# A change to a kernel

A Trainium2 kernel in Tile. Each change is traced through the code before it is run; then its result is given, and at the end why.

## The inputs

From the reference program:

~~~python
D_MODEL = 1024
BATCH = 1
SEQ = 512
DEPTH = 1
PLE_DIM = 256
MIX_WIDTH = D_MODEL
ATTN_WIDTH = MIX_WIDTH // 2
SGU_WIDTH = MIX_WIDTH - ATTN_WIDTH
HEAD_DIM = 64
N_ATTN_HEADS = ATTN_WIDTH // HEAD_DIM
N_SGU_GROUPS = 4
SGU_GROUP_DIM = SGU_WIDTH // N_SGU_GROUPS
SGU_CHUNK = 128
DILATION_PAIRS = ((128, 1), (512, 4), (2048, 16))
QBLK = 128
D_FF = ((8 * D_MODEL + 3 * 256 - 1) // (3 * 256)) * 256
PROJ_COLS = 3 * ATTN_WIDTH + 2 * SGU_WIDTH
EPS = 1e-6
NEG = -1e30
DEPTH_2 = 2
N_MIXERS = 2
N_A_LAYERS = (DEPTH_2 + 1) // 2
N_B_LAYERS = DEPTH_2 // 2
Q_BLOCK = 128
SB_HEADS = 16
SB_HEAD_DIM = D_MODEL // SB_HEADS
DSA_HEADS = 16
DSA_LATENT = 128
DSA_V_DIM = D_MODEL // DSA_HEADS
IDX_HEADS = 8
IDX_DIM = 64
TOPK_MAX = 256
DSA_IN = DSA_HEADS * DSA_LATENT + DSA_LATENT + IDX_HEADS * IDX_DIM + IDX_DIM + IDX_HEADS
NUM_BUCKETS = 32
MAX_DISTANCE = 128
FFN_DIM = 2816
CONV_W = 3
RMS_EPS = 1e-6
NEG_2 = -1e30
_drawn_inputs = setup_inputs
def setup_inputs(seed=0):
    out = dict(first_inputs(seed))
    for name, value in second_inputs(seed + 1).items():
        if name != "x":
            out[name + "_2"] = value
    return out
def setup_inputs(seed=0):
    import zlib
    import numpy as np
    out = dict(_drawn_inputs(seed))
    spreads = {}
    factors = {'sgu_ln_g': 3.478,
     'sgu_ln_b': 6.822,
     'b_pe_gate': 8.0,
     'ada_b_2': 6.372,
     'norm_mix_2': 6.356,
     'norm_ffn_2': 4.896,
     'dsa_q_norm_2': 8.0,
     'dsa_k_norm_2': 8.0,
     'rel_bias_2': 5.067,
     'ffn_conv_b_2': 8.0}
    for name, (base, spread) in spreads.items():
        noise = np.random.default_rng([zlib.crc32(name.encode()), seed]).standard_normal(out[name].shape)
        drawn = base * np.exp(spread * noise) if base else spread * noise
        out[name] = __import__('jax').numpy.asarray(drawn.astype(out[name].dtype))
    for name, factor in factors.items():
        out[name] = (out[name] * factor).astype(out[name].dtype)
    return out
~~~

## The kernel

This version passes the check below. Parts that the changes do not touch are left out, as marked.

~~~python
# ... lines 1 to 3 stand in the diff
import concourse.tile as tile
from concourse import mybir
F32 = mybir.dt.float32
F32R = mybir.dt.float32r
BF16 = mybir.dt.bfloat16
AF = mybir.ActivationFunctionType
ALU = mybir.AluOpType
PSUM = bass.MemoryType.PSUM
P = 128
S = 512
NB = S // P
D = 1024
KD = D // P
DFF = 2816
KF = DFF // P
EPS = 1e-6
NEG = -1e30
SENT = -3.0e38
# ... lines 22 to 28 stand in the diff
    ("ln_pre_mix", 8), ("sgu_ln_g", 1), ("attn_out_norm", 4), ("sgu_out_norm", 4),
    ("ln_post_mix", 8), ("ln_pre_ffn", 8), ("ln_post_ffn", 8), ("b_pe_gate", 8),
    ("norm_mix0", 8), ("norm_mix1", 8), ("norm_ffn0", 8), ("norm_ffn1", 8),
    ("dsa_q_norm", 1), ("dsa_k_norm", 1),
# ... lines 33 to 37 left out
def t5_buckets():
    out = []
    for n in range(S):
        if n < 16:
            out.append(n)
        else:
            v = 16 + int(math.log(n / 16) / math.log(128 / 16) * 16)
            out.append(min(v, 31))
    return out
class K:
# ... lines 48 to 52 left out
    def t(self, pool, shape, dt=F32, tag="t", bufs=None):
        self.n += 1
        return pool.tile(list(shape), dt, name=f"{tag}_{self.n}", tag=tag, bufs=bufs)
# ... lines 56 to 64 left out
    def matmul(self, *args, **kw):
        self.queue(self.nc.tensor.matmul(*args, **kw))
    def transpose(self, *args):
        self.queue(self.nc.tensor.transpose(*args))
    def unit(self, src, widths=(512, 512), eng=None):
# ... lines 70 to 74 left out
        for w in widths:
            hi = self.t(self.wp, [P, 512], F32R, "whi", bufs=7)
            lo = self.t(self.wp, [P, 512], F32R, "wlo", bufs=7)
# ... lines 78 to 82 left out
    def mm3(self, out, wh, wl, xh, xl, start, stop):
        mm = self.matmul
        mm(out, wl, xh, start=start, stop=False)
        mm(out, wh, xh, start=False, stop=False)
        mm(out, wh, xl, start=False, stop=stop)
    def units(self, srcs):
        nc = self.nc
        raws, out = [], [[] for _ in srcs]
        for src in srcs:
            raws.append(self.t(self.wp, [P, UNIT], F32, "raw", bufs=4))
            nc.sync.dma_start(raws[-1], src)
        for j in range(2):
            for raw, o in zip(raws, out):
                hi = self.t(self.wp, [P, 512], F32R, "whi", bufs=7)
                lo = self.t(self.wp, [P, 512], F32R, "wlo", bufs=7)
# ... lines 98 to 103 left out
        for _ in self.slab_steps(pss, parts, xs, m, per, ks, n):
            pass
    def slab_steps(self, pss, parts, xs, m=P, per=4, ks=None, n=None):
        n = n or len(xs)
        pause = False
        for k in range(n) if ks is None else ks:
            xh, xl = xs[k]
            s = slice(k % per * m, k % per * m + m)
            for ps, w in zip(pss, parts):
                if pause:
                    yield
                pause = True
                hi, lo = w[k // per]
                self.mm3(ps, hi[:, s], lo[:, s], xh, xl, k == 0, k == n - 1)
    def tokmajor(self, pss, srcs, xs):
        for _ in self.tok_steps(pss, srcs, xs):
            pass
    def tok_steps(self, pss, srcs, xs):
        w = []
        for k in range(KD):
# ... lines 124 to 126 left out
            hi, lo = w[k % 2]
            for tb in range(NB):
                ts = slice(tb * P, (tb + 1) * P)
                self.mm3(pss[tb], xh[:, ts], xl[:, ts], hi, lo, k == 0, k == KD - 1)
                if (k, tb) != (KD - 1, NB - 1):
                    yield
    def bank(self, tag):
        return self.t(self.pp, [P, S], F32, tag, bufs=BANKS[tag])
    def any_ps(self):
        self.turn = (self.turn + 1) % 5
        return self.bank("sc" if self.turn > 2 else "mm")
    def mm_ps(self):
        return self.bank("mm")
# ... lines 140 to 146 stand in the diff
        if acc is None:
            return self.square(src, self.t(pool or self.sp, [P, S], F32, tag, bufs=1))
        (eng or self.nc.gpsimd).tensor_add(acc, acc, self.square(src))
        return acc
    def square(self, src, out=None):
        sq = self.t(self.sp, [P, S], F32, "sq", bufs=2) if out is None else out
        self.nc.scalar.activation(sq, src, AF.Square)
        return sq
    def rsqrt(self, x, tag="rc", bufs=3, scale=1.0, pool=None):
        nc = self.nc
        n = x.shape[-1]
        i = self.t(self.sp, [P, 16], mybir.dt.int32, "rsi", bufs=2)[:, :n]
        nc.vector.tensor_single_scalar(i, x.bitcast(mybir.dt.int32), 1, op=ALU.logical_shift_right)
        nc.vector.tensor_scalar(i, i, -1.0, float(0x5F3759DF), op0=ALU.mult, op1=ALU.add)
        y = i.bitcast(F32)
        t = self.t(self.sp, [P, 16], F32, "rst", bufs=2)[:, :n]
        for k in range(3):
            z = self.t(pool or self.sp, [P, n], F32, tag, bufs=bufs) if k == 2 else y
            nc.vector.tensor_mul(t, y, y)
            nc.vector.scalar_tensor_tensor(t, t, -0.5, x, op0=ALU.mult, op1=ALU.mult)
            nc.vector.scalar_tensor_tensor(z, t, 1.5, y, op0=ALU.add, op1=ALU.mult)
        if scale != 1.0:
            nc.vector.tensor_scalar(z, z, scale, None, op0=ALU.mult)
        return z
    def stats(self, src, ones, out=None):
        rc = self.norm_cols(src, ones)
        return rc, self.norm_rows(rc, out)
    def norm_cols(self, src, ones):
        nc = self.nc
        pc = self.tr_ps()
        for tb in range(NB):
            self.matmul(pc[:, tb:tb + 1], src[:, tb * P:(tb + 1) * P], ones[:, 0:1], start=True, stop=True)
        ms = self.t(self.sp, [P, NB], F32, "ms", bufs=2)
        nc.vector.tensor_scalar(ms, pc[:, :NB], EPS, None, op0=ALU.add)
        rc = self.t(self.sp, [P, NB], F32, "rc", bufs=3)
        nc.gpsimd.tensor_tensor(rc, ms, self.mhalf[:, :NB], op=ALU.pow)
        return rc
    def norm_rows(self, rc, out=None):
        nc = self.nc
        pb = self.tr_ps()
        for tb in range(NB):
            self.matmul(pb[:, tb * P:(tb + 1) * P], rc[:, tb:tb + 1].to_broadcast([P, P]),
                             self.ident, start=True, stop=True)
        if out == "psum":
            return pb
        if out == "bc":
            R = self.t(self.cp, [P, D], F32, "bc", bufs=1)[:, :S]
        else:
            R = self.t(self.sp, [P, S], F32, "R", bufs=1) if out is None else out
        nc.vector.tensor_copy(R, pb)
        return R
    def split(self, src, i, kind="h", pool=None):
        pool = pool or self.xp
        hi = self.t(pool, [P, S], F32R, f"{kind}h{i}", bufs=1)
        lo = self.t(pool, [P, S], F32R, f"{kind}l{i}", bufs=1)
        self.nc.scalar.copy(hi, src)
        self.nc.vector.tensor_sub(lo, src, hi.bitcast(F32))
        return hi, lo
    def split_scaled(self, src, col, i, kind="h", pool=None):
        pool = pool or self.xp
        tags = (f"hl{2 * i}", f"hl{2 * i + 1}") if kind == "hl" else (f"{kind}h{i}", f"{kind}l{i}")
        hi, lo = (self.t(pool, [P, S], F32R, tag, bufs=1) for tag in tags)
        self.nc.scalar.activation(hi, src, AF.Copy, scale=col)
        self.nc.vector.scalar_tensor_tensor(lo, src, col, hi.bitcast(F32), op0=ALU.mult, op1=ALU.subtract)
        return hi, lo
    def col(self, name, i=0):
        c = COLS[name] + i
        return self.consts[:, c:c + 1]
    def build(self):
        tc, nc, a = self.tc, self.nc, self.a
        with ExitStack() as ctx:
            cp = ctx.enter_context(tc.tile_pool(name="const", bufs=1))
            self.wp = ctx.enter_context(tc.tile_pool(name="w", bufs=1))
            self.xp = ctx.enter_context(tc.tile_pool(name="x", bufs=1))
            self.sp = ctx.enter_context(tc.tile_pool(name="small", bufs=1))
            self.dp = ctx.enter_context(tc.tile_pool(name="dram", bufs=1, space=bass.MemoryType.DRAM))
            self.pp = ctx.enter_context(tc.tile_pool(name="banks", bufs=1, space=PSUM))
# ... lines 224 to 242 left out
            row = self.t(cp, [P, D], F32, "bc", bufs=1)[:1]
# ... lines 244 to 251 left out
            X, M, R = self.mixer_a(X)
# ... lines 253 to 273 left out
    def mixer_a(self, X):
        tc, nc, a = self.tc, self.nc, self.a
        xs = []
        def take(k):
            if k:
                nc.sync.dma_start(X[k], a["x"][:, k])
            xs.append(self.split_scaled(X[k], self.col("ln_pre_mix", k), k))
            return xs[k]
        with ExitStack() as ctx:
            mp = ctx.enter_context(tc.tile_pool(name="mixa", bufs=1))
# ... lines 284 to 289 left out
            for k in range(KD):
                acc = self.add_square(acc, X[k])
            rc0, R0 = self.stats(acc, self.ones1k)
            pv = self.four()
# ... lines 294 to 301 stand in the diff
            nc.gpsimd.affine_select(wmT, wmT, pattern=[[0, 4], [1, P]], compare_op=ALU.is_ge, fill=0.0,
                                    base=0, channel_multiplier=-1)
            bsr = self.t(pm2, [1, 512], F32, "bsr")
# ... lines 305 to 310 left out
            for tb in range(NB):
                z = self.t(pm2, [P, 512], F32, f"z{tb}")
                nc.scalar.activation(z, pz[tb], AF.Gelu_apprx_tanh, scale=rc0[:, tb:tb + 1])
                for g in range(4):
                    st = self.t(pm2, [P, 6], F32, "bnst", bufs=4)
                    nc.vector.bn_stats(st, z[:, g * P:(g + 1) * P])
                    nc.vector.bn_aggr(mv[:, tb * 4 + g, :], st)
                zt.append(z)
# ... lines 319 to 322 left out
            for g in range(4):
                gs = slice(g * P, (g + 1) * P)
# ... lines 325 to 327 left out
            nc.scalar.copy(RB, pr.rearrange("p (g i) -> p g i", g=4))
            for tb in range(NB):
                for g in range(4):
                    gs, c = slice(g * P, (g + 1) * P), tb * 4 + g
                    nc.vector.tensor_scalar(zt[tb][:, gs], zt[tb][:, gs], mv[:, c, 0:1], lnr2[:, c:c + 1],
                                            op0=ALU.subtract, op1=ALU.mult)
            sacc, ms = None, [None] * 8
            for g in range(4):
                pu = self.mm_ps()
# ... lines 337 to 341 left out
                for tb in range(NB):
                    self.matmul(pmx[:, tb * P:(tb + 1) * P], zt[tb][:, g * P:(g + 1) * P], wmT[:, g, :],
                                     start=True, stop=True)
                m = self.t(pm2, [P, S], F32, "m", bufs=2)
                nc.vector.scalar_tensor_tensor(m.rearrange("p (b i) -> p b i", b=NB),
                                               pmx.rearrange("p (b i) -> p b i", b=NB), self.col("sgu_ln_g"),
                                               RB[:, g:g + 1, :].to_broadcast([P, NB, P]), op0=ALU.mult, op1=ALU.add)
                nc.vector.tensor_mul(u, u, m)
                ms[4 + g] = self.split_scaled(u, self.col("sgu_out_norm", g), 4 + g, "m", mp)
                sacc = self.add_square(sacc, u, mp, "sacc")
            dist, base = self.dilated_bias(pm2, mp)
            gctx.close()
# ... lines 354 to 360 stand in the diff
                if j == 0:
                    self.stack_q(qs[i % 2], ps, -0.125, R0)
                else:
# ... lines 364 to 370 stand in the diff
                ps = self.sc_ps()
                self.stacked(ps, qs[h // 2 % 2], ks[h // 2], h % 2, qb)
                sb = self.t(at, [P, S], F32, "sb", bufs=2)
                nm = self.t(at, [P, 1], F32, "nm", bufs=3)
# ... lines 375 to 388 stand in the diff
                for j in (1, 0):
                    yield from project(1, j)
                    yield
                rc = self.norm_cols(sacc, self.ones512)
                for i in (2, 3):
                    for j in (1, 0):
                        yield from project(i, j)
                        if i == 2 and j == 1:
                            Rs = self.norm_rows(rc, self.t(mp, [P, S], F32, "sacc", bufs=1))
                        yield
                for n in range(8):
                    ps = self.mm_ps()
                    yield from self.slab_steps([ps], [self.unit(a["w_out"][n][:, 512:], (512,))], ms[4:])
                    m = self.t(self.xp, [P, S], F32, f"hh{n}", bufs=1)
                    nc.vector.tensor_mul(m, ps, Rs)
                    M.append(m)
                    yield
# ... lines 406 to 412 stand in the diff
                pss.append(self.mm_ps())
                self.slabs(pss[-1:], [self.unit(a["w_out"][n][:, :512], (512,))], ms[:4])
                if n == 0:
                    rc = self.norm_cols(aacc, self.ones512)
                if n == 1:
                    Ra = self.norm_rows(rc, self.t(mp, [P, S], F32, "sacc", bufs=1))
            for n in range(8):
                if n < 3:
                    ps = pss[n]
                else:
                    ps = self.mm_ps()
                    self.slabs([ps], [self.unit(a["w_out"][n][:, :512], (512,))], ms[:4])
                m = self.t(at, [P, S], F32, "sb", bufs=2)
                nc.vector.tensor_mul(m, ps, Ra)
                nc.vector.tensor_add(M[n], M[n], m)
                macc = self.add_square(macc, M[n], eng=nc.vector if n == 7 else None)
                if n:
                    nc.scalar.mul(M[n - 1], M[n - 1], self.col("ln_post_mix", n - 1))
# ... lines 431 to 457 stand in the diff
            pass
        self.order(False)
    def stack_q(self, out, src, scale, R=None):
        nc = self.nc
        if R is not None:
            f = self.t(self.sp, [P, S], F32, "sq", bufs=2)
            nc.vector.scalar_tensor_tensor(f, src, scale, R, op0=ALU.mult, op1=ALU.mult)
            src, scale = f, 1.0
        for h in range(2):
            hs, other = slice(h * 64, h * 64 + 64), slice(64 - h * 64, 128 - h * 64)
            nc.scalar.activation(out[hs, h, :], src[hs], AF.Copy, scale=scale)
            nc.vector.scalar_tensor_tensor(out[other, h, :], src[hs], scale, out[hs, h, :].bitcast(F32),
                                           op0=ALU.mult, op1=ALU.subtract)
    def stack_k(self, pool, src, R=None):
        nc = self.nc
        k = self.t(pool, [P, 2, 2, S], F32R, "k", bufs=2)
        if R is not None:
            f = self.t(self.sp, [P, S], F32, "sq", bufs=2)
            nc.vector.tensor_mul(f, src, R)
            src = f
        for h in range(2):
            hs, other = slice(h * 64, h * 64 + 64), slice(64 - h * 64, 128 - h * 64)
            nc.scalar.copy(k[hs, h, 0, :], src[hs])
            nc.vector.tensor_sub(k[hs, h, 1, :], src[hs], k[hs, h, 0, :].bitcast(F32))
            nc.sync.dma_start(k[other, h].bitcast(F32), k[hs, h].bitcast(F32))
        return k
    def stacked(self, ps, q, k, h, qb, stop=True):
# ... lines 485 to 490 left out
    def dilated_bias(self, pool, keep):
# ... lines 492 to 507 left out
        nc.vector.tensor_scalar(base, cnt, 0.0, 1e30, op0=ALU.is_equal, op1=ALU.mult)
        for c in (2, 3):
            nc.vector.tensor_scalar(t2, cnt, float(c), -math.log(c), op0=ALU.is_equal, op1=ALU.mult)
            nc.vector.tensor_add(base, base, t2)
        nc.gpsimd.affine_select(base, base, pattern=[[-1, S]], compare_op=ALU.is_ge, fill=1e30,
                                base=S - P, channel_multiplier=1)
# ... lines 514 to 545 stand in the diff
        with tc.tile_pool(name="ffn", bufs=1) as fp:
            ps = self.four()
            w = self.units([a["w_gate_up"][i] for i in range(4)])
            for k in range(KD):
                self.post(X, M, R, k)
                xs.append(self.split_scaled(X[k], self.col("ln_pre_ffn", k), k))
            self.slabs(ps, w, xs)
            for k in range(KD):
                acc = self.add_square(acc, X[k])
            _, R = self.stats(acc, self.ones1k)
            self.ada = (step for l in range(2) for step in self.ada_steps(l))
            hs = []
            for n in range(KF):
                if n > 1:
                    for j in range(2):
                        ps.append(self.any_ps())
# ... lines 562 to 573 left out
            for k in range(2):
                e = self.t(self.sp, [P, S], F32, "sq", bufs=2)
                nc.scalar.dma_start(e, a["p"][:, k])
                hi = self.t(fp, [P, S], F32R, "g", bufs=2)
                lo = self.t(fp, [P, S], F32R, "u", bufs=2)
# ... lines 579 to 588 left out
            _, R = self.stats(macc, self.ones1k, out="psum")
            E = []
            for n in range(8):
# ... lines 592 to 594 left out
                hi, lo = w[n % 4 // 2]
# ... lines 596 to 622 left out
        ps = self.any_ps()
# ... lines 624 to 631 left out
        for _ in range(n):
# ... lines 633 to 635 left out
        for i, (src, row, out) in enumerate(jobs):
# ... lines 637 to 641 left out
    def ada_steps(self, l):
# ... lines 643 to 655 left out
        for _ in range(3):
            yield
        pt = self.tr_ps()
# ... lines 659 to 681 left out
    def enter(self, X, b, ws):
# ... lines 683 to 685 left out
        self.slabs(pss, w, self.xd, ks=range(0, 2))
        rc = self.norm_cols(self.acc, self.ones1k)
        self.slabs(pss, w, self.xd, ks=range(2, 3))
        R = self.norm_rows(rc)
        self.slabs(pss, w, self.xd, ks=range(3, KD))
# ... lines 691 to 698 left out
        def operand(pool, tag):
            xs = []
            for k in range(KD):
                hi = self.t(self.xp, [P, S], F32R, f"hh{k}", bufs=1)
                lo = self.t(self.xp, [P, S], F32R, f"hl{k}", bufs=1)
# ... lines 704 to 711 left out
    def project(self, X, src, ms, l, gate, b):
# ... lines 713 to 717 left out
                yield from self.slab_steps(state["ps"], state["w"], ms, ks=[j], n=KD)
                yield
            state["k"] = k
        def early():
            yield from start(KD - 2)
            state["ps"].append(self.sc_ps())
            state["w"].append(self.unit(src[3]))
            yield from self.slab_steps(state["ps"][3:], state["w"][3:], ms, ks=range(KD - 2), n=KD)
            yield
            yield from start(KD - 1)
        def rest():
            self.begin()
            ps, w = state["ps"], state["w"]
            self.slabs(ps, w, ms, ks=range(state["k"], KD))
            for n in range(KD):
                if not ps:
                    ps = [self.mm_ps()]
                    self.slabs(ps, [self.unit(src[n])], ms)
                self.residual(X, n, ps.pop(0), l, gate, b)
        return early, rest
    def mixer_sb(self, X):
        tc, nc, a = self.tc, self.nc, self.a
        with tc.tile_pool(name="sb", bufs=1) as mp:
# ... lines 741 to 743 left out
            nc.vector.tensor_copy(identb, self.ident)
            dmask = self.t(mp, [P, S], F32, "keep", bufs=2)[:, :P]
            nc.vector.memset(dmask, 0.0)
            nc.gpsimd.affine_select(dmask, dmask, pattern=[[-1, P]], compare_op=ALU.is_gt, fill=NEG, base=0, channel_multiplier=1)
            dmaskb = self.t(mp, [P, P], BF16, "dmaskb")
# ... lines 749 to 755 stand in the diff
                    self.stack_q(qs[i % 2], src, 0.125)
                else:
                    ks[i] = self.stack_k(mp, src)
            xs = operand(mp, lambda k: f"mh{k}" if k < 6 else f"ml{k - 6}")
            for i in range(2):
                for j in range(2):
                    take(i, j, slab(2 * i + j))
# ... lines 763 to 769 stand in the diff
                ps = self.sc_ps()
                self.stacked(ps, qs[h // 2 % 2], ks[h // 2], h % 2, qb, False)
# ... lines 772 to 797 stand in the diff
                        pq = self.mm_ps()
                        yield from self.slab_steps([pq], [self.unit(w[8 + 2 * i + j])], xs)
                        take(i, j, pq)
                        yield
                yield from early()
# ... lines 803 to 809 stand in the diff
        with tc.tile_pool(name="ffn", bufs=1) as fp:
            w = a["ffn_w_up"][l]
            cc = self.t(fp, [P, 4, 44], F32, "conv")
# ... lines 813 to 815 left out
            hs = []
            for n in range(KF):
                ys = []
                for j in range(2):
# ... lines 820 to 828 left out
                    nc.scalar.activation(y, ps, AF.Identity, bias=cc[:, 3, f:f + 1], scale=tap[2])
                    for d in (1, 2):
                        nc.vector.scalar_tensor_tensor(y[:, d:], ps[:, :S - d], tap[2 - d], y[:, d:], op0=ALU.mult, op1=ALU.add)
                    ys.append(y)
# ... lines 833 to 835 left out
                hs.append(self.split(g, n, "H", fp))
            self.begin()
            for n in range(8):
                ps = self.down(a["ffn_w_down"][l, n], hs)
                self.step(2)
                self.residual(X, n, ps, l, 5, 2 * l + 2)
    def mixer_dsa(self, X):
        tc, nc, a = self.tc, self.nc, self.a
        with ExitStack() as ctx:
            Tw = self.Tw
            mp = ctx.enter_context(tc.tile_pool(name="dsa", bufs=1))
            w = a["dsa_w_in"]
# ... lines 848 to 855 stand in the diff
                    nc.vector.scalar_tensor_tensor(q[other, h, :], u[hs], bias[hs], q[hs, h, :].bitcast(F32),
                                                   op0=ALU.add, op1=ALU.subtract)
                return q
# ... lines 859 to 870 stand in the diff
                if h == 0:
                    nc.vector.tensor_sub(ki[hs, 0, 1, :], pk[0:64], ki[hs, 0, 0, :].bitcast(F32))
                else:
                    nc.scalar.copy(ki[hs, 0, 1, :], ki[0:64, 0, 1, :].bitcast(F32))
            wiT = self.t(mp, [P, S], F32, "Th", bufs=2)[:IH]
            nc.scalar.mul(wiT, pk[64:72], IH ** -0.5)
            pw = self.tr_ps()
            for qb in range(NB):
                self.transpose(pw[:, qb * IH:(qb + 1) * IH], wiT[:, qb * P:(qb + 1) * P], self.ident[:IH, :IH])
            wi = self.t(mp, [P, NB, IH], F32, "wi")
            nc.vector.tensor_copy(wi, pw[:, :NB * IH].rearrange("p (b h) -> p b h", b=NB))
            work, left = [None] * NB, {}
            def index(qb, h):
                L = (qb + 1) * P
                if h == 0:
                    work[qb] = self.t(mp, [P, L], F32, f"isc{qb}")
# ... lines 887 to 893 stand in the diff
                else:
                    nc.vector.scalar_tensor_tensor(isc[:, :L], r[:, :L], wi[:, qb, h:h + 1], isc[:, :L],
                                                   op0=ALU.mult, op1=ALU.add)
                if h == IH - 1:
                    nc.gpsimd.affine_select(isc[:, L - P:L], isc[:, L - P:L], pattern=[[-1, P]], compare_op=ALU.is_ge,
                                            fill=NEG, base=0, channel_multiplier=1)
                    left[qb] = TOPK // 8
            def rounds(n):
                for _ in range(n):
# ... lines 903 to 908 left out
                    L = (qb + 1) * P
                    m8 = self.t(mp, [P, 8], F32, "m8", bufs=8)
                    nc.vector.max(m8, work[qb][:, :L])
                    nc.vector.match_replace(work[qb][:, :L], m8, work[qb][:, :L], SENT)
            ones32 = self.t(mp, [P, 32], F32, "ones32")
            nc.vector.memset(ones32, 1.0 / DH / 8)
            Q, rq = [], []
            def query(h):
                pq = self.mm_ps()
                yield from self.slab_steps([pq], [self.unit(w[6 + h], eng=nc.gpsimd)], xs)
# ... lines 919 to 921 left out
            def norms(h, n=4):
                rows = self.t(self.sp, [P, S], F32, "R", bufs=1)
                for j in range(n):
                    sq = self.square(Q[h - n + 1 + j])
# ... lines 926 to 930 left out
                yield
                pt = self.sc_ps()
                for qb in range(NB):
                    self.transpose(pt[:, qb * P:qb * P + 32 * n], rows[:32 * n, qb * P:(qb + 1) * P], self.ident[:32 * n, :32 * n])
                ms_ = self.t(mp, [P, NB, n], F32, f"qms{n}", bufs=2)
                nc.vector.tensor_scalar(ms_, pt.rearrange("p (b j r) -> p b j r", b=NB, j=4)[:, :, :n, 0], EPS, None, op0=ALU.add)
                r_ = self.rsqrt(ms_.rearrange("p b j -> p (b j)"), f"rq{h}", 1, 128.0 ** -0.5, mp)
                neg = self.t(mp, [P, NB * n], F32, f"rn{h}")
                nc.vector.tensor_scalar(neg, r_, -1.0, None, op0=ALU.mult)
                inv = self.t(mp, [P, NB * n], F32, f"ri{h}")
                nc.vector.reciprocal(inv, r_)
                for j in range(n):
                    rq.append([x.rearrange("p (b j) -> p b j", b=NB)[:, :, j] for x in (r_, neg, inv)])
            V = []
            def ahead():
                norm = iter(())
                for h in range(5):
                    if h == 4:
                        wu = self.unit(a["dsa_w_uv"])
                    for _ in query(h):
                        yield
                        next(norm, None)
                    yield
                    if h == 2:
                        sq = self.square(lat)
# ... lines 956 to 974 stand in the diff
                    for _ in query(h):
                        yield
                        next(norm, None)
                    yield
# ... lines 979 to 982 left out
            nc.scalar.copy(lh, lat)
            nc.vector.tensor_sub(ll, lat, lh.bitcast(F32))
            kn, steps = [], ahead()
            self.order(True)
            for _ in range(6):
                next(steps)
            n = 0
            for qb in (3, 2, 1):
                for h in range(IH):
                    index(qb, h)
                    next(steps)
                    n += 1
                    rounds(n % 2)
            for _ in steps:
# ... lines 997 to 1001 left out
            pick = [None] * NB
            for qb in range(NB):
                L = (qb + 1) * P
                if qb == 0:
                    pk_ = self.t(mp, [P, L], F32, "pick0")
                    nc.vector.memset(pk_, 0.0)
                else:
                    pk_ = work[qb]
                    nc.vector.tensor_scalar(pk_[:, :L], work[qb][:, :L], SENT, NEG, op0=ALU.not_equal, op1=ALU.mult)
                nc.gpsimd.affine_select(pk_[:, L - P:L], pk_[:, L - P:L], pattern=[[-1, P]], compare_op=ALU.is_ge,
# ... lines 1012 to 1043 stand in the diff
                for h in range(10, 16):
                    for _ in query(h):
                        yield
                        next(norm, None)
                    yield
                    if h in (11, 13, 15):
                        norm = norms(h, 4 if h == 11 else 2)
                for _ in early():
# ... lines 1052 to 1064 stand in the diff
            v = b[min(max(x - P + 1, 0), S - 1)]
            if runs and runs[-1][0] == v:
                runs[-1][2] = x + 1
            else:
                runs.append([v, x, x + 1])
        for v, x0, x1 in runs:
            nc.gpsimd.tensor_copy(row[:, x0:x1], rb[:, v:v + 1].to_broadcast([DH, x1 - x0]))
        self.Tw = self.dp.tile([DH, 1024], F32, name="Tw", tag="Tw")
        nc.gpsimd.dma_start(self.Tw, row)
def lay_out(i):
    import numpy as np
# ... lines 1076 to 1083 left out
    def pairs(a, b):
# ... lines 1085 to 1116 left out
    sb, ds, up = i["sb_w_in_2"][0], i["dsa_w_in_2"][0], i["ffn_w_up_2"]
# ... lines 1118 to 1149 left out
~~~

## The check

Each version is built for the chip and then run in the instruction-level simulator with its race detector on. The run must end, and the outputs must be finite and agree with the reference within bounds. A version can fail by a data race, a semaphore race, a deadlock, NaN or inf, wrong values, a read of memory that it has not written, or a refusal by the build. The simulator fills memory that was never written with NaN and refuses most reads of bytes that still belong to an earlier tile. Tile gives a tile its slot at its first write; tiles of one tag take their slots in the order in which the code first writes them, while other ready work may be reordered; a deadlock over slots is found when the kernel is built.

## Change 1, to the kernel above

~~~diff
--- before.py
+++ after.py
@@ -1,3 +1,4 @@
+import itertools
 import math
 from contextlib import ExitStack
 import concourse.bass as bass
@@ -22,7 +23,7 @@
 TOPK = 128
 AH, SBH, DH, IH = 8, 16, 16, 8
 UNIT = 1024
-BANKS = {"mm": 3, "sc": 2, "po": 1}
+BANKS = {"mm": 3, "sc": 2, "tt": 2, "po": 1}
 COLS = {}
 _n = 0
 for _name, _w in (
@@ -140,7 +141,7 @@
     def sc_ps(self):
         return self.bank("sc")
     def tr_ps(self):
-        return self.t(self.pp, [P, 2, S], F32, "tt", bufs=1)[:, 0, :]
+        return self.bank("tt")
     def four(self):
         return [self.bank("mm"), self.bank("mm"), self.bank("mm"), self.bank("po")]
     def add_square(self, acc, src, pool=None, tag="acc", eng=None):
@@ -294,8 +295,15 @@
             self.tokmajor(pv, [w0[8 + i] for i in range(4)], xs)
             V = []
             for tb in range(NB):
-                v = self.t(mp, [P, 512], F32, f"v{tb}")
-                nc.scalar.activation(v, pv[tb], AF.Copy, scale=rc0[:, tb:tb + 1])
+                c = rc0[:, tb:tb + 1]
+                if tb == NB - 1:
+                    v = self.t(mp, [P, 512], F32, f"v{tb}")
+                    nc.scalar.activation(v, pv[tb], AF.Copy, scale=c)
+                else:
+                    v = self.t(mp, [P, AH, P], F32R, f"v{tb}")
+                    src = pv[tb].rearrange("p (h d) -> p h d", d=64)
+                    nc.scalar.activation(v[:, :, :64], src, AF.Copy, scale=c)
+                    nc.vector.scalar_tensor_tensor(v[:, :, 64:], src, c, v[:, :, :64].bitcast(F32), op0=ALU.mult, op1=ALU.subtract)
                 V.append(v)
             wmT = self.t(pm2, [P, 4, P], F32, "wmT")
             nc.scalar.dma_start(wmT, a["wsT"])
@@ -354,7 +362,7 @@
             at = ctx.enter_context(tc.tile_pool(name="atta", bufs=1))
             qs = [self.t(at, [P, 2, S], F32R, f"qs{b}") for b in range(2)]
             self.rel_bias(at)
-            aacc, ks = [None], {}
+            aacc, ks, o = [None], {}, [None]
             def project(i, j):
                 ps = self.mm_ps()
                 yield from self.slab_steps([ps], [self.unit(w0[12 + 2 * i + j])], xs)
@@ -364,7 +372,7 @@
                     ks[i] = self.stack_k(at, ps, R0)
             bias = {}
             def block(h, qb):
-                if qb == 0:
+                if qb == NB - 1:
                     bias[h] = self.t(at, [P, S], F32, "Bt", bufs=1)
                     nc.vector.scalar_tensor_tensor(bias[h], dist, 2.0 ** (-8.0 * (h + 1.0) / AH), base, op0=ALU.mult, op1=ALU.add)
                 L = (qb + 1) * P
@@ -375,14 +383,18 @@
                 nc.vector.tensor_tensor_reduce(sb[:, :L], ps[:, :L], bias[h][:, S - L:], scale=1.0,
                                                scalar=3.0e38, op0=ALU.add, op1=ALU.min, accum_out=nm)
                 return self.softmax(at, sb, nm, L, -1.0)
-            def av(i, A):
-                o, tr, mul = self.av(at, A, lambda kb, h: V[kb][:, (2 * i + h) * 64:(2 * i + h + 1) * 64], nc.scalar.copy)
+            def av(h, A):
+                out, tr, mul = self.av(at, A, V, h, nc.scalar.copy)
                 def end():
-                    if i < 2:
-                        ms[i] = self.split_scaled(o, self.col("attn_out_norm", i), i, "m", mp)
-                    else:
-                        ms[i] = self.split_scaled(o, self.col("attn_out_norm", i), i, "hl")
-                    aacc[0] = self.add_square(aacc[0], o)
+                    i, hs = h // 2, slice(h % 2 * 64, h % 2 * 64 + 64)
+                    if h % 2 == 0:
+                        o[0] = self.t(at, [P, S], F32, "o", bufs=1)
+                    nc.scalar.copy(o[0][hs], out[64:])
+                    nc.vector.tensor_add(o[0][hs], o[0][hs], out[:64])
+                    if h % 2 == 0:
+                        return
+                    ms[i] = self.split_scaled(o[0], self.col("attn_out_norm", i), i, *(("m", mp) if i < 2 else ("hl",)))
+                    aacc[0] = self.add_square(aacc[0], o[0])
                 return tr, mul, end
             M, macc = [], None
             def filler():
@@ -406,7 +418,7 @@
             for j in (1, 0):
                 for _ in project(0, j):
                     pass
-            self.attend(AH // 2, block, av, filler(), (18, 16, 14, 12, 12), 8)
+            self.attend(AH, block, av, filler(), (6, 7, 7, 8, 8, 7, 11, 11, 11), 8)
             aacc = aacc[0]
             pss = []
             for n in range(3):
@@ -431,27 +443,26 @@
             nc.scalar.mul(M[7], M[7], self.col("ln_post_mix", 7))
         _, R = self.stats(macc, self.ones1k, out="bc")
         return X, M, R
-    def attend(self, pairs, block, av, filler, budget, ahead=0):
-        A = None
+    def attend(self, heads, block, av, filler, budget, ahead=0):
+        A, KB = None, (0, 1, 3, 2)
         self.order(True)
         for _ in range(ahead):
             next(filler, None)
-        for i in range(-1, pairs):
-            nxt, n = [[], []], budget[i + 1]
-            share = (0, 2, 3, 4, 5, 6, 7, 8, 9)
-            if i >= 0:
-                tr, mul, end = av(i, A)
-            for s in range(8):
-                if i + 1 < pairs:
-                    nxt[s // NB].append(block(2 * i + 2 + s // NB, s % NB))
-                if i >= 0 and s % 2:
-                    tr(s // 2)
-                    if s > 1:
-                        mul(s // 2 - 1)
-                for _ in range(share[s + 1] * n // share[8] - share[s] * n // share[8]):
+        for h in range(-1, heads):
+            nxt, n = [None] * NB, budget[h + 1]
+            if h >= 0:
+                tr, mul, end = av(h, A)
+            for j in range(NB):
+                if h + 1 < heads:
+                    nxt[NB - 1 - j] = block(h + 1, NB - 1 - j)
+                if h >= 0:
+                    tr(KB[j])
+                    if j:
+                        mul(KB[j - 1])
+                for _ in range((j + 1) * n // NB - j * n // NB):
                     next(filler, None)
-            if i >= 0:
-                mul(NB - 1)
+            if h >= 0:
+                mul(KB[-1])
                 end()
             A = nxt
         for _ in filler:
@@ -514,32 +525,51 @@
         return dist, base
     def softmax(self, pool, sb, nm, L, sign):
         nc = self.nc
-        e = self.t(pool, [P, L], F32, f"A{L}", bufs=4)
+        e = self.t(pool, [P, L], F32, f"A{L}", bufs=1 + L // 300)
         den = self.t(pool, [P, 1], F32, "den", bufs=3)
         nc.scalar.activation(e, sb[:, :L], AF.Exp, bias=nm, scale=sign, accum_out=den)
         rd = self.t(pool, [P, 1], F32, "rd", bufs=2)
         nc.vector.reciprocal(rd, den)
         nc.vector.tensor_scalar(e, e, rd, None, op0=ALU.mult)
         return e
-    def av(self, pool, A, V, copy):
+    def av(self, pool, A, V, h, copy):
         nc = self.nc
         out, at = self.bank("po"), {}
         def tr(kb):
             n = S - kb * P
-            pt = self.t(self.pp, [P, 2, S], F32, "tt", bufs=1)
-            for h in range(2):
-                for qb in range(kb, NB):
-                    self.transpose(pt[:, h, (qb - kb) * P:(qb - kb + 1) * P], A[h][qb][:, kb * P:(kb + 1) * P], self.ident)
-            at[kb] = self.t(pool, [P, 2, S], F32, "AT", bufs=2)
-            if copy is None:
-                nc.vector.tensor_copy(at[kb][:, 0, :n], pt[:, 0, :n])
-                nc.scalar.copy(at[kb][:, 1, :n], pt[:, 1, :n])
-            else:
-                copy(at[kb][:, :, :n], pt[:, :, :n])
+            pt = self.bank("tt")
+            for qb in range(kb, NB):
+                self.transpose(pt[:, (qb - kb) * P:(qb - kb + 1) * P], A[qb][:, kb * P:(kb + 1) * P], self.ident)
+            hi = self.t(pool, [P, S], F32R, "ATh", bufs=2)
+            if kb == NB - 1:
+                copy(hi[:, :n].bitcast(F32), pt[:, :n])
+                at[kb] = hi.bitcast(F32)
+                return
+            lo = self.t(pool, [P, S], F32R, "ATl", bufs=2)
+            copy(hi[:, :n], pt[:, :n])
+            nc.vector.tensor_sub(lo[:, :n], pt[:, :n], hi[:, :n].bitcast(F32))
+            at[kb] = hi, lo
         def mul(kb):
-            for h in range(2):
-                self.matmul(out[h * 64:h * 64 + 64, kb * P:], V(kb, h), at[kb][:, h, :S - kb * P], start=kb == 0, stop=kb == NB - 1)
+            if kb == NB - 1:
+                self.matmul(out[:64, kb * P:], V[kb][:, h * 64:h * 64 + 64], at[kb][:, :P], start=False, stop=False)
+                return
+            for j in range(2):
+                self.matmul(out[:, kb * P:], V[kb][:, h, :], at[kb][j][:, :S - kb * P], start=kb + j == 0, stop=kb + j == NB - 1)
         return out, tr, mul
+    def put_v(self, v, tb, half, ps):
+        nc = self.nc
+        if tb == NB - 1:
+            nc.scalar.copy(v[:, half * 512:(half + 1) * 512], ps)
+            return
+        hs, ps = slice(half * 8, half * 8 + 8), ps.rearrange("p (h d) -> p h d", d=64)
+        nc.scalar.copy(v[:, hs, :64], ps)
+        nc.vector.tensor_sub(v[:, hs, 64:], ps, v[:, hs, :64].bitcast(F32))
+    def gather(self, out, h, m):
+        nc, (hi, lo), hs = self.nc, m, slice(h % 2 * 64, h % 2 * 64 + 64)
+        nc.scalar.copy(hi[hs], out[:64])
+        t = self.t(self.sp, [P, S], F32, "sq", bufs=2)
+        nc.vector.tensor_sub(t[hs], out[:64], hi[hs].bitcast(F32))
+        nc.vector.tensor_add(lo[hs], t[hs], out[64:])
     def ffn_a(self, X, M, R):
         tc, nc, a = self.tc, self.nc, self.a
         acc, xs = None, []
@@ -749,7 +779,7 @@
             nc.vector.tensor_copy(dmaskb, dmask)
             zero = self.t(mp, [P, 1], F32, "zero")
             nc.vector.memset(zero, 0.0)
-            V = [self.t(mp, [P, 1024], F32, f"v{tb}") for tb in range(NB)]
+            V = [self.t(mp, [P, 16, P], F32R, f"v{tb}") if tb < NB - 1 else self.t(mp, [P, 1024], F32, f"v{tb}") for tb in range(NB)]
             qs, ks = [self.t(mp, [P, 2, S], F32R, f"qs{b}") for b in range(2)], {}
             def take(i, j, src):
                 if j == 0:
@@ -763,7 +793,7 @@
             def values(half, pv):
                 yield from self.tok_steps(pv, [w[4 * half + i] for i in range(4)], xs)
                 for tb in range(NB):
-                    nc.scalar.copy(V[tb][:, half * 512:(half + 1) * 512], pv[tb])
+                    self.put_v(V[tb], tb, half, pv[tb])
             ms = []
             def block(h, qb):
                 L = (qb + 1) * P
@@ -772,26 +802,26 @@
                 self.matmul(ps[:, L - P:L], identb, dmaskb, start=False, stop=True)
                 keep = self.t(mp, [P, S], F32, "keep", bufs=2)
                 nc.scalar.activation(keep[:, :L], ps[:, :L], AF.Sigmoid, scale=-1.0)
-                beta = self.t(mp, [P, L], F32, f"A{L}", bufs=4)
+                beta = self.t(mp, [P, L], F32, f"A{L}", bufs=1 + L // 300)
                 nc.scalar.activation(beta, ps[:, :L], AF.Sigmoid)
                 nc.vector.tensor_tensor_scan(keep[:, :L][:, ::-1], keep[:, :L][:, ::-1], zero.to_broadcast([P, L]), 1.0,
                                              op0=ALU.mult, op1=ALU.add)
                 nc.gpsimd.tensor_mul(beta[:, :L - 1], beta[:, :L - 1], keep[:, 1:L])
                 return beta
-            def av(i, A):
-                o, tr, mul = self.av(mp, A, lambda kb, h: V[kb][:, (2 * i + h) * 64:(2 * i + h + 1) * 64], None if i == 7 else nc.vector.tensor_copy)
+            def av(h, A):
+                out, tr, mul = self.av(mp, A, V, h, nc.vector.tensor_copy if h < 12 else nc.scalar.copy)
                 def end():
-                    if i < 6:
-                        ms.append(self.split(o, i, "m", mp))
-                        return
-                    m = self.t(mp, [P, 2, 2, S], F32R, "k", bufs=2)
-                    nc.scalar.copy(m[:, 0, 0, :], o)
-                    nc.vector.tensor_sub(m[:, 0, 1, :], o, m[:, 0, 0, :].bitcast(F32))
-                    ms.append((m[:, 0, 0, :], m[:, 0, 1, :]))
+                    if h % 2 == 0:
+                        i = h // 2
+                        if i < 6:
+                            ms.append([self.t(mp, [P, S], F32R, f"m{x}{i}") for x in "hl"])
+                        else:
+                            m = self.t(mp, [P, 2, 2, S], F32R, "k", bufs=2)
+                            ms.append([m[:, 0, j, :] for j in range(2)])
+                    self.gather(out, h, ms[-1])
                 return tr, mul, end
             def filler():
-                tt = self.t(self.pp, [P, 2, S], F32, "tt", bufs=1)
-                yield from values(1, [tt[:, 0, :], tt[:, 1, :], self.bank("po"), self.mm_ps()])
+                yield from values(1, [self.bank("tt"), self.bank("tt"), self.bank("po"), self.mm_ps()])
                 yield
                 for i in range(2, 8):
                     for j in (1, 0):
@@ -803,7 +833,7 @@
             for _ in values(0, [self.mm_ps(), self.mm_ps(), self.mm_ps(), self.sc_ps()]):
                 pass
             early, rest = self.project(X, a["sb_w_out"], ms, 0, 2, 1)
-            self.attend(SBH // 2, block, av, filler(), (38, 16, 16, 16, 16, 16, 13, 10, 12))
+            self.attend(SBH, block, av, filler(), (34, 4, 7, 7, 8, 8, 8, 8, 8, 8, 8, 8, 8, 8, 8, 8, 9))
             rest()
     def ffn_conv(self, X, l):
         tc, nc, a = self.tc, self.nc, self.a
@@ -848,8 +878,11 @@
             slab, operand = self.enter(X, 2, [w[i] for i in range(4)])
             xs = operand(mp, lambda k: f"q{8 + k}")
             lat = slab(0, self.t(mp, [P, S], F32, "q13"))
+            both = []
             def index_query(i, u, bias):
-                q = self.t(mp, [P, 2, S], F32R, f"v{i}")
+                if i % 2 == 0:
+                    both.append(self.t(mp, [P, 2, 2, S], F32R, f"v{i // 2}"))
+                q = both[-1][:, i % 2]
                 for h in range(2):
                     hs, other = slice(h * 64, h * 64 + 64), slice(64 - h * 64, 128 - h * 64)
                     nc.scalar.activation(q[hs, h, :], u[hs], AF.Identity, bias=bias[hs])
@@ -859,12 +892,12 @@
             qi = [index_query(i, *slab(1 + i, raw=True)) for i in range(3)]
             pq = self.mm_ps()
             self.slabs([pq], [self.unit(w[4])], xs)
-            q = self.t(mp, [P, 2, S], F32R, "v3")
+            q = both[-1][:, 1]
             self.stack_q(q, pq, 1.0)
             qi.append(q)
             pk = self.mm_ps()
             self.slabs([pk[:72]], [self.unit(w[5], (288, 288))], xs, m=72)
-            ki = self.t(mp, [P, 1, 2, S], F32R, "AT", bufs=2)
+            ki = self.t(mp, [P, 1, 2, S], F32R, "v3")
             for h in range(2):
                 hs = slice(h * 64, h * 64 + 64)
                 nc.scalar.copy(ki[hs, 0, 0, :], pk[0:64])
@@ -887,7 +920,7 @@
                 isc = work[qb]
                 ps = self.sc_ps()
                 self.stacked(ps, qi[h // 2], ki, h % 2, qb)
-                r = self.t(mp, [P, S], F32, "sb", bufs=2)
+                r = self.t(mp, [P, S], F32, "sb", bufs=4)
                 nc.scalar.activation(r[:, :L], ps[:, :L], AF.Relu)
                 if h == 0:
                     nc.vector.tensor_scalar(isc[:, :L], r[:, :L], wi[:, qb, 0:1], None, op0=ALU.mult)
@@ -956,19 +989,18 @@
                     if h == 3:
                         rc = self.norm_cols(sq, self.ones128)
                         norm = norms(3)
-                Rk = self.norm_rows(rc, self.t(mp, [P, S], F32, "bm", bufs=2))
+                Rk = self.norm_rows(rc, self.t(mp, [P, S], F32, "sb", bufs=4))
                 gg = self.t(mp, [P, 1], F32, "gg")
                 nc.vector.tensor_mul(gg, self.col("dsa_q_norm"), self.col("dsa_k_norm"))
                 kn.append(self.t(mp, [P, S], F32, "kn"))
                 nc.vector.scalar_tensor_tensor(kn[0], lat, gg, Rk, op0=ALU.mult, op1=ALU.mult)
-                for tb in range(NB):
-                    V.append(self.t(mp, [P, 1024], F32, f"v{tb}"))
+                V.extend([self.t(mp, [P, 16, P], F32R, f"v{tb}") if tb < NB - 1 else self.t(mp, [P, 1024], F32, f"v{tb}") for tb in range(NB)])
                 for half in range(2):
                     for tb in range(NB):
                         ts = slice(tb * P, (tb + 1) * P)
                         ps = self.mm_ps()
                         self.mm3(ps, lh[:, ts], ll[:, ts], wu[half][0], wu[half][1], True, True)
-                        nc.scalar.copy(V[tb][:, half * 512:(half + 1) * 512], ps)
+                        self.put_v(V[tb], tb, half, ps)
                         yield
                         next(norm, None)
                 for h in range(5, 10):
@@ -1012,32 +1044,36 @@
                                         fill=NEG, base=0, channel_multiplier=1)
                 pick[qb] = pk_
             ms = []
-            Ts = {}
+            def biases():
+                for h in range(DH):
+                    th = self.t(mp, [P, S], F32, "Th", bufs=2)
+                    nc.sync.dma_start(th, bass.AP(tensor=Tw.tensor, offset=Tw.offset + h * 1024, ap=[[1, P], [1, S]]))
+                    for qb in reversed(range(NB)):
+                        L = (qb + 1) * P
+                        bm = self.t(mp, [P, S], F32, "sb", bufs=4)
+                        nc.scalar.activation(bm[:, :L], th[:, :L][:, ::-1], AF.Copy, scale=rq[h][2][:, qb:qb + 1])
+                        nc.gpsimd.tensor_add(bm[:, :L], bm[:, :L], pick[qb][:, :L])
+                        yield bm
+            bias = biases()
+            bms = [next(bias) for _ in range(2)]
             def block(h, qb):
-                if qb == 0:
-                    Ts[h] = self.t(mp, [P, S], F32, "Th", bufs=2)
-                    nc.sync.dma_start(Ts[h], bass.AP(tensor=Tw.tensor, offset=Tw.offset + h * 1024, ap=[[1, P], [1, S]]))
                 L = (qb + 1) * P
                 ps = self.sc_ps()
                 self.matmul(ps[:, :L], Q[h][:, qb * P:(qb + 1) * P], kn[:, :L], start=True, stop=True)
                 r, neg, inv = (x[:, qb:qb + 1] for x in rq[h])
-                bm = self.t(mp, [P, S], F32, "bm", bufs=2)
-                nc.scalar.activation(bm[:, :L], Ts[h][:, :L][:, ::-1], AF.Copy, scale=inv)
-                nc.gpsimd.tensor_add(bm[:, :L], bm[:, :L], pick[qb][:, :L])
-                sb = self.t(mp, [P, S], F32, "sb", bufs=2)
+                bm = bms.pop(0)
                 nm = self.t(mp, [P, 1], F32, "nm", bufs=4)
-                nc.vector.tensor_tensor_reduce(sb[:, :L], ps[:, :L], bm[:, :L], scale=1.0, scalar=SENT,
+                nc.vector.tensor_tensor_reduce(bm[:, :L], ps[:, :L], bm[:, :L], scale=1.0, scalar=SENT,
                                                op0=ALU.add, op1=ALU.max, accum_out=nm)
                 nc.vector.tensor_scalar(nm, nm, neg, None, op0=ALU.mult)
-                return self.softmax(mp, sb, nm, L, r)
-            def av(i, A):
-                o, tr, mul = self.av(mp, A, lambda kb, h: V[kb][:, (2 * i + h) * 64:(2 * i + h + 1) * 64], nc.scalar.copy)
+                bms.extend(itertools.islice(bias, 1))
+                return self.softmax(mp, bm, nm, L, r)
+            def av(h, A):
+                out, tr, mul = self.av(mp, A, V, h, nc.scalar.copy)
                 def end():
-                    hi = self.t(mp, [P, S], F32R, f"q{2 * i}")
-                    lo = self.t(mp, [P, S], F32R, f"q{2 * i + 1}")
-                    nc.scalar.copy(hi, o)
-                    nc.vector.tensor_sub(lo, o, hi.bitcast(F32))
-                    ms.append((hi, lo))
+                    if h % 2 == 0:
+                        ms.append([self.t(mp, [P, S], F32R, f"q{h + j}") for j in range(2)])
+                    self.gather(out, h, ms[-1])
                 return tr, mul, end
             def filler():
                 norm = iter(())
@@ -1052,13 +1088,13 @@
                     yield
                     next(norm, None)
             early, rest = self.project(X, a["dsa_w_out"], ms, 1, 2, 3)
-            self.attend(DH // 2, block, av, filler(), (8, 8, 8, 9, 9, 8, 8, 8, 7))
+            self.attend(DH, block, av, filler(), (5, 5, 5, 5, 5, 5, 5, 5, 5, 5, 5, 5, 5, 5, 5, 5, 5))
             rest()
     def rel_bias(self, pool):
         nc, a = self.nc, self.a
         rb = self.t(self.cp, [DH, 32], F32, "rb")
         nc.gpsimd.dma_start(rb, a["rel_bias"])
-        row = self.t(pool, [P, 2, S], F32, "AT", bufs=2).rearrange("p a b -> p (a b)")[:DH]
+        row = self.t(pool, [P, 2, 2, S], F32R, "k", bufs=2)[:, 0].rearrange("p a b -> p (a b)")[:DH].bitcast(F32)
         b = t5_buckets()
         runs = []
         for x in range(1024):
~~~

### Trace

1. Hunks in order.
- `BANKS` gains `"tt": 2`; `tr_ps` takes one bank of it.
- `mixer_a` V: three F32R tiles `[P, 8, 128]` (hi in `:64`, lo in `64:`), the last block plain F32.
- `o = [None]`; `Bt` built at `qb == NB - 1`; `av`, `end` per head; nine budgets.
- `attend`: per head, `qb` 3..0, `KB = (0, 1, 3, 2)`.
- `softmax`, `beta`: `A{L}` bufs `1 + L // 300`.
- `av`: tags `ATh`, `ATl`, new matmul flags; new `put_v`, `gather`.
- `mixer_sb`: V `[P, 16, 128]`, `gather`, two `tt` banks in the filler, 17 budgets.
- `mixer_dsa`: `both` on `v0`, `v1`; `ki` on `v3`; `sb` bufs 4; generator `biases()`; 17 budgets of 5.
- `rel_bias`: `row` on tag `k`.

2. PSUM count: 3 + 2 + 2 + 1 = 8 banks, the number the Trainium skill's "PSUM — Partial Sum Buffer" page gives per partition.

3. Accumulation into `out`. The order is `mul(0), mul(1), mul(3), mul(2)`. `start=kb + j == 0` holds only for kb=0, j=0, which writes 128 partitions × 512 columns. `stop=kb + j == NB - 1` holds only for kb=2, j=1 (kb=1 reaches 2; kb=3 passes `stop=False`), the last matmul issued. Rows `:64` hold Vhi·A plus block 3, rows `64:` hold Vlo·A, and `end`/`gather` add the halves into `hs`. The sum is complete.

4. `A{L}` slots: L=128, 256 get 1; 384, 512 get 2. Do the single slots block? At j=2 `block(h+1, 1)` writes A256; the old A256 is read by `tr(0)`, `tr(1)` at j=0, 1. At j=3 `block(h+1, 0)` writes A128; the old one is read by `tr(0)` only. All readers precede the new write.

5. `ATh` (bufs 2): `tr(3)` takes the slot of `tr(0)`, whose reader `mul(0)` was issued at j=1; `tr(2)` takes that of `tr(1)`, with `mul(1)` at j=2. `ATl` has three tiles per head, each replaced after its `mul`. No cycle here.

6. `mixer_sb` filler holds both `tt` banks and `po`. `tok_steps` yields 8·4 − 1 = 31 times; the 32nd `next` issues `put_v`. Budget 34 falls in h=−1, so the banks are released before `tr(0)` of head 0. Heads 2, 3 need `qs[1]`, `ks[1]`, made earlier by `take`.

7. `mixer_sb` q/k timing. If `unit` returns one part list, `slab_steps` over 8 chunks yields 7 times plus one `yield`: 8 steps per slab, 16 per pair. After 33 steps for values, pair i=2 completes near step 49. Cumulative budgets: 34, 38, 45, 52 through h=−1, 0, 1, 2. `block(4, 3)` runs at the start of h=3, after 52. It finds `ks[2]`. `qs[0]` is rewritten near step 49, inside h=2, when `block(3, ·)` reads `qs[1]`; head 1's blocks ended in h=0. Pair 3 completes at 65; cumulative through h=4 is 52+8+8 = 68, needed at h=5. The rewrite of `qs[1]` at 65 lies in h=4, after head 3's blocks. The margin of 3 persists at 8 per head.

8. `mixer_a` timing. `ahead` 8 finishes `project(1, 1)`; steps 9–16 finish `project(1, 0)`, inside h=0 (14 then 21); `block(2, 3)` comes at h=1. Pair 2: k at 24, q at 32; cumulative 21, 28, 36 through h=0, 1, 2; `qs[0]` is rewritten in h=2, head 4 starts at h=3. Pair 3: q at 48; cumulative 44, 51 through h=3, 4; head 6 starts at h=5. `ks` (bufs 2): `row` takes a `k` slot first, `ks[0]` the second, `ks[1]` waits for the `tensor_copy` loop on `row` and its store to `Tw`, issued earlier. The `hl4..hl7` writes at h=5, 7 follow the last `xs` read at step 48.

9. `mixer_dsa`: when is `rq[h]` filled, and when is it read? `biases()` runs two ahead: `bms` starts with (0,3), (0,2); each `block` pulls one more. `block(g, 1)` pulls (g+1, 3), evaluating `rq[g+1][2]` at trace time. `block(g, 1)` runs in iteration h = g−1, at j=2. So `rq[h+2]` is needed at j=2 of iteration h.

10. Which entries exist before `attend`? `norms(3)` appends heads 0–3. The loop `for h in range(5, 10)` has its tail left out; the filler's `norms(h, 4 if h == 11 else 2)` covers 8–11, 12–13, 14–15, so 4–7 come from `ahead`. `rq[8]` is needed at h=6, j=2.

11. Filler steps. `query(h)` yields 7 times, then one `yield`: 8 steps per head. Step 16 stops at the `yield` after query 11; step 17 creates `norms(11)` and yields. From step 18 to step 24 each step advances `norm`. The number of yields in `norms` is partly left out; at most about 4 + 2, so `rq[8..11]` appear near step 23–24. Budget 5 splits 1, 1, 1, 2. At h=6, j=2 the count is 7·5 + 2 = 37. Closed with margin.

12. `rq[12]`: needed at h=10, j=2, count 57; `norms(13)` is created at step 33, done near 37. `rq[14]`: needed at h=12, j=2, count 67; created at 49, done near 53, advanced in the `early()` loop. All present.

13. Tags `q{h + j}`: `end(h)` overwrites `q{h}`, `q{h+1}`; head h+1's blocks ran in iteration h. `xs` on `q8..q15` is read until step 48 (iteration h=8, count 45→50); `end(8)` follows at 50. But does `query(10)` allocate over a live `xs` tag? Lines 919–921 are left out; the order of queries is unchanged.

14. `early()` indexes `ms` at trace time. DSA: it starts at step 49, in h=8, with `ms` holding 4 entries; `start(KD - 2)` walks k=0..5 over three banks. Each k costs 2 yields plus one `yield`: 3 steps. Step 49 issues the first `mm3` of k=0; k=j starts at step 49+3j. k=4 starts at 61, k=5 at 64. Iteration h ends at 5(h+2): `ms[4]` is complete after `end(9)` at 55, `ms[5]` after `end(11)` at 65. Step 64 lies in h=11 at j=3 (steps 64, 65), before `end(11)`.

15. Follow it. `ms[5]` was appended at `end(10)`, so indexing works, but only partitions `:64` of `q10`, `q11` are written; `gather` for h=11 writes `64:` later. `mm3` at step 64 reads all 128 partitions. Is the count exact? `for _ in early():` is followed by `yield`; step 48 stops after query 15; step 49 runs the first `mm3` of k=0 and stops at the pause. Steps 49, 50, 51 cover k=0, so k=5 begins at 64. The visible lines 718–719 show `ks=[j]` then `yield`; three banks follow from `state["ps"][3:]`. Extra yields in the left-out lines would shift this by one or more; two would close it.

16. `mixer_sb`: `early` starts at 33 + 96 + 1 = 130; cumulative through h=11 is 52 + 72 = 124, through h=12 132. `ms[0..5]` are complete by then. `start(KD - 1)` begins after 18 + 6 steps, at 154, beyond 157 − 9 = 148, inside h=15, with `ms[6]` complete since h=13.

17. SBUF: V doubles for three tiles, `A` tags shrink; the total cannot be formed from the printed lines. Partition-shifted operands (`t[hs]` with `out[64:]`) have one SBUF tensor input from PSUM's side each, and the two SBUF-free pairs stay legal: `o[0][hs]` plus one PSUM input.

18. Weighing. The fault of steps 14–15 is fixed by trace order, hence certain on every schedule if the yield count holds: partitions 64–127 of the new `q10`/`q11` tiles still belong to the earlier tiles when the matmul reads them. A space refusal would come earlier but is unshown. The forecast is a refused read of another tile's bytes.

Verdict before the run: it reads memory that it has not written, or goes out of bounds (chance of passing: 22 in 100).

### Result

The version read memory that it had not written, or went out of bounds.

~~~text
RuntimeError: Attempt to read data for sbuf tensor q10_3533_14164 (id: 2925) accessed memory that's potentially conflicting with
  - q10_3040_12773 (line 56, 
~~~

## Trying a fix

Step 15 found it: `q10_3533`, the tag `end(10)` opens, is read at step 64 before `end(11)` fills its upper half, still `q10_3040`'s. The message is cut. By the same count, `k=6` at step 73 precedes `end(13)` at 75. Smaller later budgets must delay both reads.

~~~diff
--- before.py
+++ after.py
@@ -1089,5 +1089,5 @@
                     next(norm, None)
             early, rest = self.project(X, a["dsa_w_out"], ms, 1, 2, 3)
-            self.attend(DH, block, av, filler(), (5, 5, 5, 5, 5, 5, 5, 5, 5, 5, 5, 5, 5, 5, 5, 5, 5))
+            self.attend(DH, block, av, filler(), (5, 5, 5, 5, 5, 5, 5, 5, 4, 4, 4, 4, 4, 4, 4, 4, 4))
             rest()
     def rel_bias(self, pool):
~~~

`end(11)` now follows step 60 and `end(13)` step 68, ahead of the reads at 64 and 73. `rq[12]` is needed at count 54 and `rq[14]` at 62, still after their likely creation near 37 and 53. No tile or bank is added. The left-out yields could shift the counts, but there are margins of four. The remaining risk is a later fault in values or races that the refused read hid. Chance of passing: 80 in 100.

The patched version passed the check.

The pass confirms that every read of `ms` in `early()` now follows its writes; it does not confirm the left-out yields. The patch cures the fault by step counts alone and gives up some filler steps beside heads 7–13. "margins of four" holds for `k=5` (60 against 64); `k=6` has five. Where `rq` is filled rested on left-out lines. `mixer_sb` relies on similar counts, with room. The patched version was not run on a chip.

## Why change 1 failed

The rule comes from the code and the message: Tile follows trace order, so a read traced before a write does not wait for it, and the simulator refuses most reads of another tile's bytes, this matmul's among them. In the original kernel `end` wrote whole tiles before `ms.append((hi, lo))`, so an entry that could be indexed was complete.

A chip would multiply stale values into two projection banks at k=5 (steps 64, 65) and, by the same count, into three at k=6 (steps 73–75), and give wrong outputs; not run.

The trace in hindsight. Steps 14–15 decided it; the message shows that hidden yields, if any, did not close the gap at k=5, and that space sufficed. Step 7, "After 33 steps for values": the 32nd `next` reaches the filler's `yield`, so 32; pairs complete at 48 and 64, margin 4. Step 16, "33 + 96 + 1 = 130" and "154": 129 and 153; the conclusion holds. Step 13, "`xs` on `q8..q15`", was a guess on left-out lines: the printed `operand` puts `hi`, `lo` on `hh{k}`, `hl{k}`. Steps 10–12 and 14–16 also rested on left-out lines. Step 15, "two would close it", holds for k=5 only: the trace missed that k=6 starts at step 73, before `end(13)` at 75, and a shift of two leaves it at 75, still too early. Step 17, "SBUF-free pairs", is wrong: each of those instructions has one SBUF input and one PSUM input. The patched version keeps both reads after the writes.

To carry over. When a tile is published to a list after only half its partitions are written, and an interleaved generator reads that list, count the generator's steps against the budgets to confirm that each read is traced after the second half's write.
